# A change to a kernel

A Trainium2 kernel in raw Bass. Each change is traced through the code before it is run; then its result is given, and at the end why.

## The inputs

From the reference program:

~~~python
D_MODEL = 1024
BATCH = 1
SEQ = 1024
DEPTH = 2
DEC_BATCH = 1
DEC_SEQ = 32
PAST_LEN = 256
CHUNK = 64
QBLOCK = 128
HEAD_DIM = 64
N_RET = 6
N_FOX = 6
N_DIFF = 6
DIFF_QK = HEAD_DIM // 2
RET_W = N_RET * HEAD_DIM
FOX_W = N_FOX * HEAD_DIM
DIFF_W = N_DIFF * HEAD_DIM
MIX_W = RET_W + FOX_W + DIFF_W
IN_W = 4 * RET_W + 3 * FOX_W + N_FOX + 3 * DIFF_W
D_FF = 4 * D_MODEL
ROPE_THETA = 10000.0
EPS = 1e-6
FORGET_BIAS = 3.0
kernel_name = 'hybrid_streaming_encoder_step'
_drawn_inputs = setup_inputs
def setup_inputs(seed: int = 0) -> dict:
    key = jax.random.key(seed)
    ks = jax.random.split(key, 32)
    f32 = jnp.float32
    def nrm(k, shape, scale):
        return jax.random.normal(k, shape, f32) * scale
    return {
        'x_prompt': nrm(ks[0], (BATCH, SEQ, D_MODEL), 1.0),
        'x_sample': nrm(ks[1], (DEC_BATCH, DEC_SEQ, D_MODEL), 1.0),
        'cache_fox_k': nrm(ks[2], (DEPTH, DEC_BATCH, PAST_LEN, N_FOX, HEAD_DIM), 1.0),
        'cache_fox_v': nrm(ks[3], (DEPTH, DEC_BATCH, PAST_LEN, N_FOX, HEAD_DIM), 1.0),
        'cache_fox_logf': jax.nn.log_sigmoid(nrm(ks[4], (DEPTH, DEC_BATCH, PAST_LEN, N_FOX), 1.0) + FORGET_BIAS),
        'cache_diff_k': nrm(ks[5], (DEPTH, DEC_BATCH, PAST_LEN, N_DIFF, HEAD_DIM), 1.0),
        'cache_diff_v': nrm(ks[6], (DEPTH, DEC_BATCH, PAST_LEN, N_DIFF, HEAD_DIM), 1.0),
        'state_ret': nrm(ks[7], (DEPTH, DEC_BATCH, N_RET, HEAD_DIM, HEAD_DIM), 0.5),
        'c_prompt': nrm(ks[8], (BATCH, D_MODEL), 1.0),
        'c_sample': nrm(ks[9], (DEC_BATCH, D_MODEL), 1.0),
        'norm1_g': 1.0 + nrm(ks[10], (DEPTH, D_MODEL), 0.05),
        'norm2_g': 1.0 + nrm(ks[11], (DEPTH, D_MODEL), 0.05),
        'w_ada': nrm(ks[12], (DEPTH, D_MODEL, 6 * D_MODEL), D_MODEL ** -0.5),
        'b_ada': nrm(ks[13], (DEPTH, 6 * D_MODEL), 0.02),
        'w_in': nrm(ks[14], (DEPTH, D_MODEL, IN_W), D_MODEL ** -0.5),
        'b_forget': FORGET_BIAS + nrm(ks[15], (DEPTH, N_FOX), 0.1),
        'ret_norm_g': 1.0 + nrm(ks[16], (DEPTH, RET_W), 0.05),
        'ret_norm_b': nrm(ks[17], (DEPTH, RET_W), 0.02),
        'lam_q1': nrm(ks[18], (DEPTH, DIFF_QK), 0.1),
        'lam_k1': nrm(ks[19], (DEPTH, DIFF_QK), 0.1),
        'lam_q2': nrm(ks[20], (DEPTH, DIFF_QK), 0.1),
        'lam_k2': nrm(ks[21], (DEPTH, DIFF_QK), 0.1),
        'diff_norm_g': 1.0 + nrm(ks[22], (DEPTH, DIFF_W), 0.05),
        'w_out': nrm(ks[23], (DEPTH, MIX_W, D_MODEL), MIX_W ** -0.5),
        'w_up': nrm(ks[24], (DEPTH, D_MODEL, D_FF), D_MODEL ** -0.5),
        'w_down': nrm(ks[25], (DEPTH, D_FF, D_MODEL), D_FF ** -0.5),
        'final_g': 1.0 + nrm(ks[26], (D_MODEL,), 0.05),
    }
def setup_inputs(seed=0):
    import zlib
    import numpy as np
    out = dict(_drawn_inputs(seed))
    spreads = {}
    factors = {'cache_fox_logf': 12.008,
     'ret_norm_g': 3.54,
     'ret_norm_b': 8.0,
     'lam_q1': 3.147,
     'lam_q2': 2.898,
     'lam_k2': 5.83,
     'diff_norm_g': 2.706}
    for name, (base, spread) in spreads.items():
        noise = np.random.default_rng([zlib.crc32(name.encode()), seed]).standard_normal(out[name].shape)
        drawn = base * np.exp(spread * noise) if base else spread * noise
        out[name] = __import__('jax').numpy.asarray(drawn.astype(out[name].dtype))
    for name, factor in factors.items():
        out[name] = (out[name] * factor).astype(out[name].dtype)
    return out
~~~

## The kernel

This version passes the check below. Parts that the changes do not touch are left out, as marked.

~~~python
import numpy as np
import concourse.bass as bass
import concourse.mybir as mybir
D, FF, L = 1024, 4096, 2
TP, TS, PAST, CHUNK = 1024, 32, 256, 64
T = TP + TS
KB = D // 128
HD, PAIRS = 64, 3
GW = 352
GROUPS = T // GW
QT = 9
NKEY = T + PAST
# ... lines 13 to 16 left out
PAIR_BASE = [0, 16, 29]
OUT_BASE = [12, 25, 38]
# ... lines 19 to 21 left out
EPS = 1e-6
# ... lines 23 to 25 left out
def rows(t):
    return 128 if t < 8 else TS
# ... lines 28 to 32 left out
def key_products():
    out = []
    for qb in range(2):
        for kt in range(4 * qb + 4):
            q0 = max(128 * kt, 512 * qb)
            out.append((qb, q0, 512 * (qb + 1) - q0, 128 * kt, 128, kt, kt >= 4 * qb, kt == 0, kt == 4 * qb + 3))
    out += [(2, TP, TS, TP, TS, 8, True, True, False), (2, TP, TS, T, 128, 9, False, False, False),
            (2, TP, TS, T + 128, 128, 10, False, False, True)]
    return out
PRODUCTS = key_products()
# ... lines 43 to 50 stand in the diff
    def mark(self, ins):
        ins.then_inc(self.sem, 1)
        self.k += 1
        return self.k
    def link(self, ins):
        self.eng.wait_ge(self.sem, self.mark(ins))
    def wait(self, k):
        self.eng.wait_ge(self.sem, k)
    def restart(self, settle):
        if self.k:
            self.eng.wait_ge(self.sem, self.k)
            settle(self.eng)
            self.eng.sem_clear(self.sem)
            self.k = 0
def build(nc, I, O):
    F32, F32R, BF = mybir.dt.float32, mybir.dt.float32r, mybir.dt.bfloat16
    ALU, ACT, AX = mybir.AluOpType, mybir.ActivationFunctionType, mybir.AxisListType
# ... lines 68 to 79 left out
    h_hi = sb("h_hi", [128, KB * T], F32R)
    h_lo = sb("h_lo", [128, KB * T], F32R)
# ... lines 82 to 90 left out
    head_mean = sb("head_mean", [128, 128])
# ... lines 92 to 96 left out
    consts = sb("consts", [128, 4])
# ... lines 98 to 112 left out
    nm = sb("nm", [128, 9])
    nm_hi = sb("nm_hi", [128, 9], F32R)
    nm_parts = sb("nm_parts", [128, 9, 2])
# ... lines 116 to 131 left out
    kT, e = at("kT", [128, NKEY], F32, region_b)
    qT, e = at("qT", [128, T], F32, e)
    v_tok, e = at("v_tok", [128, 11, 3, HD], F32, e)
    pT, _ = at("pT", [128, 2, 512], F32, e)
    qk_tok, e = at("qk_tok", [128, 2, 256], F32, e)
# ... lines 137 to 144 left out
    stack_k, stack_q = [None, None], [None, None]
    e = own
    for z in range(2):
        stack_k[z], e = at(f"stack_k{z}", [128, NKEY], F32R, e)
        stack_q[z], e = at(f"stack_q{z}", [128, T], F32R, e)
# ... lines 150 to 161 left out
    ps = nc.alloc_psum_tensor("ps", [128, 8, 512], F32)
# ... lines 163 to 165 left out
    passed, const_in, layer_in, act_self, dve_self, pool_hi = S("passed"), S("const_in"), S("layer_in"), S("act_self"), S("dve_self"), S("pool_hi")
# ... lines 167 to 182 left out
    M = []
    for m in range(3):
        names = ["proj", "qk_kept", "v_kept", "turned", "qkT_kept", "o_ps", "o_kept", "stat", "rstd", "normed",
                 "mix_turned", "mix_hi_kept", "mix_lo_kept", "kv_out", "cache_k", "cache_v"]
        names += [["u_ps", "state_kept", "s_ps", "s_kept", "gate_ps", "gate_exp", "gate_kept", "y_pre", "y_gated",
                   "decay_in", "state_in", "state_out"],
# ... lines 189 to 195 stand in the diff
    CONSTS = [(ident[:], "c_ident"), (mean_of[:], "c_mean"), (ident_bf[:], "c_ident_bf"), (mask_bf[:], "c_mask"),
              (sel[:], "c_sel"), (head_mean[:], "c_head_mean"), (rope_r[:], "c_rope_r"), (rope_d[:], "c_rope_d"), (kw_t[:], "c_kw"), (qw_t[:], "c_qw"),
              (cd_t[:], "c_cd"), (consts[:], "c_consts"), (final_g[:], "final_g"), (x[:], "x"), (cond[:], "c")]
    LAYER = [(ada_bias[:], "b_ada"), (norm_g[:], "norm_g"), (vec[:], "vec"), (bias_f[:], "b_forget"), (lam_v[:], "lam"),
             (lam_c[:], "c_lam")]
    def settle(e):
        e.sem_inc(passed, 1)
    def from_layer(name, li):
        src = I[name][ds(li, 1)]
        dims = "abcdef"[:len(src.shape) - 1]
        return src.rearrange(f"o {' '.join(dims)} -> (o {dims[0]}) {' '.join(dims[1:])}")
    def pair_ap(a, n):
        src = a[ds(n, 1)]
# ... lines 209 to 214 left out
    with nc.Block() as block:
# ... lines 216 to 233 left out
        def _(pool):
            pool.sem_inc(raw_used, PRIME - 1)
            def split(li, u, uc, slot, width, used):
# ... lines 237 to 239 left out
                pool.tensor_copy(w_hi[:, slot, 0:width], raw[:, uc % 2, 0:width]).then_inc(pool_hi, 1)
                pool.wait_ge(pool_hi, 1)
                pool.sem_clear(pool_hi)
                pool.tensor_tensor(w_lo[:, slot, 0:width], raw[:, uc % 2, 0:width], w_hi[:, slot, 0:width].bitcast(F32),
# ... lines 244 to 249 stand in the diff
                for m in range(3):
                    slots += [0, 1, 2, 0][:UNITS[m]] * PAIRS + [0, 1] * (OUT_UNITS // 2)
                for u, slot in enumerate(slots):
# ... lines 253 to 258 stand in the diff
                        used_after[0] = li * NU + r * 2 + (MLP_BASE + s + 1)
                        split(li, li * (NU // 2) + r + (MLP_BASE // 2 + 1), s, s, UNIT,
                              li * NU + r * 2 + (MLP_BASE + s - 1 + 1))
        @block.tensor
        def _(pe):
            mm = nc.tensor.matmul
            turn = nc.tensor.transpose
# ... lines 266 to 302 left out
            def pairs(m, li):
# ... lines 304 to 306 left out
                with pe.Fori(0, PAIRS) as j:
                    n = li * PAIRS + j
                    ub = li * NU + j * UNITS[m] + PAIR_BASE[m]
                    def turn_qk(t):
                        r, bank = rows(t), 4 + t % 2
                        if t == 0 and m == 0:
                            pe.wait_ge(s["mix_hi_kept"], n * 3 + 1)
                            pe.wait_ge(s["mix_lo_kept"], n * 3 + 1)
# ... lines 315 to 320 stand in the diff
                        turn(ps[:, bank, 128:128 + r], qk_tok[0:r, t % 2, 128:256], ident[0:r, 0:r]).then_inc(s["turned"], 1)
                    pe.wait_ge(w_ready, ub + 3)
                    for t in range(QT):
                        if t >= 2:
                            pe.wait_ge(s["qk_kept"], n * 9 + (t - 1))
                            pe.wait_ge(s["v_kept"], n * 9 + (t - 1))
# ... lines 327 to 333 stand in the diff
                        if t:
                            turn_qk(t - 1)
                    pe.wait_ge(s["proj"], n * 9 + 9)
                    pe.sem_inc(w_used, 3)
                    turn_qk(8)
                    pe.wait_ge(s["qkT_kept"], n * 9 + 9)
# ... lines 340 to 352 left out
            def retention(s, n, ub):
# ... lines 354 to 371 left out
                for i in range(18):
# ... lines 373 to 381 left out
                    bank = 6 + i % 2
# ... lines 383 to 394 left out
                for g in range(GROUPS):
                    for k in range(KB):
                        for w, low in PASSES:
                            last = mm(ps[:, g, 0:GW], w[:, 0, k * 128:(k + 1) * 128],
                                      (h_lo if low else h_hi)[:, k * T + g * GW:k * T + (g + 1) * GW],
                                      start=(k == 0 and w is w_hi and not low), stop=(k == KB - 1 and low == 1))
                    last.then_inc(s["gate_ps"], 1)
# ... lines 402 to 458 stand in the diff
                def score(a, i):
# ... lines 460 to 465 stand in the diff
                    settle(pe)
                    diagonal = diagonal and not (qb == 2 and m == 2)
                    todo = operands(a, True)
                    for y, (sk, sq_, rk) in enumerate(todo):
                        last = mm(ps[0:kr, 4 + g % 2, 0:w], sk[0:rk, k0:k0 + kr], sq_[0:rk, q0:q0 + w], start=(y == 0),
# ... lines 471 to 475 left out
                    last.then_inc(s["st"], 1)
                def weigh(a, i):
                    qb, q0, w, k0, kr, vt, diagonal, first, end = PRODUCTS[i]
                    g, o, h = a * NP + i, 3 * a + qb, head_of(m, a)
                    if first and o >= 2:
                        pe.wait_ge(s["blocked"], n * (NC * 3) + (o - 1))
                    pe.wait_ge(s["exped"], n * (NC * NP) + (g + 1))
                    settle(pe)
# ... lines 484 to 509 stand in the diff
                c = li * 3 + m
                settle(pe)
                with pe.Fori(0, 2) as r:
                    for s in range(2):
                        pe.wait_ge(w_ready, li * NU + r * 2 + (OUT_BASE[m] + s + 1))
# ... lines 515 to 526 left out
            def forget(li):
# ... lines 528 to 544 left out
                for b in range(2):
                    for t in range(4 * b + 4):
                        c0 = max(128 * t, 512 * b)
# ... lines 548 to 614 left out
        def _(act):
# ... lines 616 to 624 left out
            act.sem_inc(M[2]["rstd_kept"], 1)
# ... lines 626 to 655 left out
            def norm(li, c, which, p):
# ... lines 657 to 659 left out
                for g in range(GROUPS):
# ... lines 661 to 665 left out
                    for k in range(KB):
                        act.wait_ge(tn_ready, c * 24 + (g * KB + k + 1))
                        for a, b, q in segments(g):
                            last = A(h_hi[:, k * T + a:k * T + b], tn[:, k % 2, a - g * GW:b - g * GW], ACT.Identity,
                                     bias=mod[:, shift + k, q:q + 1])
                        last.then_inc(hi_ready, 1)
                done()
            def pairs(m, li):
# ... lines 674 to 676 left out
                if m:
                    fixed, none = consts[:, 3:4], consts[:, 2:3]
                    for z in ((1,) if m == 1 else (0, 1)):
                        own_.mark(A(stack_k[z][96:128, :], none[96:128].to_broadcast([32, NKEY]), ACT.Identity,
                                    bias=fixed[96:128]))
                    if m == 1:
                        own_.mark(A(stack_q[1][64:96, :], none[64:96].to_broadcast([32, T]), ACT.Identity,
                                    bias=fixed[64:96]))
                    own_.restart(settle)
                settle(act)
                with act.Fori(0, PAIRS) as j:
                    n = li * PAIRS + j
                    def turned(t):
                        r, c0 = rows(t), 128 * t
# ... lines 691 to 696 stand in the diff
                        if t == 0:
                            if m:
                                act.wait_ge(s["kv_out"], n * (STORES[m] * 16) + 1)
                                act.wait_ge(s["mix_lo_kept"], n * 3 + 1)
# ... lines 701 to 703 left out
                                act.dma_start(states[:, 17, :], pair_ap(I["state"], n)).then_inc(s["state_in"], 16)
                            else:
                                act.dma_start(kT[:, T:NKEY], pair_ap(I["cache_k"][m - 1], n)).then_inc(s["cache_k"], 16)
# ... lines 707 to 713 stand in the diff
                    turned(8)
                    if m:
                        act.wait_ge(s["qkT_kept"], n * 9 + 9)
                        act.dma_start(pair_ap(O["k"][m - 1], n), kT[:, 0:T]).then_inc(s["kv_out"], 16)
                        act.wait_ge(s["v_kept"], n * 9 + 9)
                        for h in range(2):
                            act.dma_start(pair_ap(O["v_p"][m - 1], n)[:, :, 64 * h:64 * h + 64],
                                          v_tok[:, 0:8, 2 * h, :]).then_inc(s["kv_out"], 16)
                        act.dma_start(pair_ap(O["v_s"][m - 1], n).rearrange("p (h d) -> p h d", h=2),
                                      v_tok[0:TS, 8, 0:3:2, :]).then_inc(s["kv_out"], 16)
# ... lines 724 to 729 left out
                    if m == 0:
                        act.wait_ge(s["stat"], n + 1)
                        own_.link(A(st2[:], st1[:], ACT.Ln, bias=eps, scale=1.0 / HD))
                        A(st2[:], st2[:], ACT.Exp, bias=zero, scale=-0.5).then_inc(s["rstd"], 1)
                    if m == 0:
                        for g in range(GROUPS):
# ... lines 736 to 739 left out
                            A(z, z, ACT.Exp, bias=zero, scale=-1.0).then_inc(s["gate_exp"], 1)
                    for i, (bank, c0, w) in enumerate(((4, 0, 512), (5, 512, 512), (3, 1024, 32)) if m == 0 else ()):
                        act.wait_ge(s["mix_turned"], n * 3 + (i + 1))
                        settle(act)
                        if m == 0:
# ... lines 745 to 747 left out
                            A(mix_hi[:, ds(j * T + c0, w)], sq_r[:, c0:c0 + w], ACT.Copy).then_inc(s["mix_hi_kept"], 1)
                    own_.restart(settle)
                if m:
                    act.wait_ge(s["kv_out"], (li + 1) * (PAIRS * STORES[m] * 16) + 1)
# ... lines 752 to 793 stand in the diff
                    if g >= 2:
                        act.wait_ge(s["pv"], n * (NC * NP) + (g - 1))
                    act.wait_ge(s["st"], n * (NC * NP) + (g + 1))
                    A(pT[0:kr, g % 2, 0:w], ps[0:kr, 4 + g % 2, 0:w], ACT.Exp, bias=zero[0:kr]).then_inc(s["exped"], 1)
                def inverse(a, qb):
                    o, h = 3 * a + qb, head_of(m, a)
                    act.wait_ge(s["pv"], n * (NC * NP) + (a * NP + BLOCK_END[qb] + 1))
                    if m == 2 and a % 2:
                        dst = kT
                        if qb == 0:
                            act.wait_ge(s["kv_out"], (n + 1) * (STORES[m] * 16) + 1)
# ... lines 805 to 841 stand in the diff
                        act.wait_ge(s["blocked"], (n + 1) * (NC * 3))
                    else:
                        act.wait_ge(s["scaled"], n * 3 + (g + 1))
                    settle(act)
                    A(mix_hi[:, ds(j * T + g * GW, GW)], qT[:, g * GW:(g + 1) * GW],
                      ACT.Copy).then_inc(s["mix_hi_kept"], 1)
            def forget(li):
# ... lines 849 to 855 left out
                A(fe[:], fe[:], ACT.Ln, bias=one[0:6]).then_inc(f_ln, 1)
# ... lines 857 to 862 left out
            def mlp(li):
                begin(act, li, 10)
                settle(act)
                with act.Fori(0, MLP_CHUNKS) as f:
                    n = li * MLP_CHUNKS + f
                    for b in range(FB):
                        for g in range(GROUPS):
# ... lines 870 to 877 left out
                            A(act_hi[:, b * T + g * GW:b * T + (g + 1) * GW], relu_b[:, i % 2, :], ACT.Square,
                              bias=zero).then_inc(up_hi, 1)
# ... lines 880 to 912 left out
        def _(dve):
# ... lines 914 to 922 left out
                dve.sem_inc(M[m]["mix_lo_kept"], 1)
# ... lines 924 to 956 left out
            def norm(li, c, which, p):
                begin(dve, li, p)
                shift = 24 * which
                def scaled(i):
# ... lines 961 to 984 left out
            def rotate(m, t, bank):
                half = 32 if m == 0 else 16
                r = rows(t)
                tab = rope_r if m == 0 else rope_d
                tmp = rope_tmp
                G = 256 // (2 * half)
                src = ps[0:r, bank, 0:256].rearrange("p (g s d) -> p g s d", g=G, s=2)
                dst = qk_tok[0:r, t % 2, :].rearrange("p (g s d) -> p g s d", g=G, s=2)
                both = tmp[0:r, 0:256].rearrange("p (g s d) -> p g s d", g=G, s=2)
                t2 = tmp[0:r, 256:384].rearrange("p (g d) -> p g d", g=G)
                t1 = tmp[0:r, 384:512].rearrange("p (g d) -> p g d", g=G)
                cos = tab[0:r, t, 0, :].unsqueeze(1).to_broadcast([r, G, half])
                sin = tab[0:r, t, 1, :].unsqueeze(1).to_broadcast([r, G, half])
                own_.mark(v.tensor_tensor(both[:, :, 0, :], src[:, :, 0, :], cos, ALU.mult))
                own_.mark(v.tensor_tensor(both[:, :, 1, :], src[:, :, 1, :], cos, ALU.mult))
                own_.mark(v.tensor_tensor(t2, src[:, :, 1, :], sin, ALU.mult))
                link(v.tensor_tensor(t1, src[:, :, 0, :], sin, ALU.mult))
                own_.mark(v.tensor_tensor(dst[:, :, 0, :], both[:, :, 0, :], t2, ALU.subtract))
                return v.tensor_tensor(dst[:, :, 1, :], both[:, :, 1, :], t1, ALU.add)
            def pairs(m, li):
# ... lines 1005 to 1013 left out
                with dve.Fori(0, PAIRS) as j:
                    n = li * PAIRS + j
                    if m == 1:
                        v.tensor_copy(sel_pair[:], sel[:, ds(j * 2, 2), :]).then_inc(s["sel_kept"], 1)
                    for t in range(QT):
                        r = rows(t)
# ... lines 1020 to 1028 stand in the diff
                            else:
                                link(last)
                                for h in range(2):
                                    last = v.tensor_scalar(o_tok[0:r, t, 64 * h:64 * h + 64],
                                                           qk_tok[0:r, t % 2, 128 + 64 * h:192 + 64 * h],
                                                           kw_t[0:r, t // 8, ds(j * 2 + h, 1)], None, ALU.mult)
                                last.then_inc(s["qk_kept"], 1)
# ... lines 1036 to 1042 left out
            def retention(s, n, j):
# ... lines 1044 to 1064 left out
                for i in range(18):
                    t, h = divmod(i, 2)
                    r = rows(t)
                    if i + 1 < 18:
                        decayed(i + 1)
# ... lines 1070 to 1114 stand in the diff
                    dst = (kT if m == 2 and a % 2 else qT)[64 * h:64 * h + 64, c0:c0 + w]
                    y = qT[64 * h:64 * h + 64, c0:c0 + w]
                    dve.wait_ge(s["inverse"], n * (NC * 3) + (o + 1))
                    last = v.tensor_tensor(dst, ps[64 * h:64 * h + 64, 6 + o % 2, 0:w], dst, ALU.mult)
                    if m == 2 and a % 2:
# ... lines 1120 to 1145 stand in the diff
                    dve.wait_ge(s["o_kept"], n * 18 + 18)
                    o = o_tok[:].rearrange("p t (h d) -> p (t h) d", h=2)
                    sqs = sq_r[:].rearrange("p (a d) -> p a d", d=64)
                    link(v.tensor_reduce(st3[:], o, AX.X, ALU.add))
# ... lines 1150 to 1152 left out
                    v.tensor_reduce(st1[:], sqs, AX.X, ALU.add).then_inc(s["stat"], 1)
                    dve.wait_ge(s["rstd"], n + 1)
                    v.tensor_tensor(o, o, st2[:].unsqueeze(2).to_broadcast([128, 18, 64]), ALU.mult).then_inc(s["normed"], 1)
# ... lines 1156 to 1159 left out
                    for i, (bank, c0, w) in enumerate(((4, 0, 512), (5, 512, 512), (3, 1024, 32))):
                        y = sq_r[:, c0:c0 + w]
                        dve.wait_ge(s["y_pre"], n * 3 + (i + 1))
                        if i == 0:
                            own_.wait(own_.k)
                        v.tensor_tensor(y, y, gate[:, c0:c0 + w], ALU.mult).then_inc(s["y_gated"], 1)
# ... lines 1166 to 1224 left out
            def mlp(li):
                begin(dve, li, 10)
                settle(dve)
                with dve.Fori(0, MLP_CHUNKS) as f:
                    n = li * MLP_CHUNKS + f
                    for b in range(FB):
                        for g in range(GROUPS):
# ... lines 1232 to 1237 left out
                            c0 = b * T + g * GW
# ... lines 1239 to 1260 left out
            for g in range(GROUPS):
                dve.wait_ge(rb_ready, 2 * L * 3 + g + 1)
                for k in range(KB):
# ... lines 1264 to 1270 stand in the diff
    def rope(half):
        inv = f(10000.0) ** (-np.arange(half, dtype=f) / f(half))
        ang = pos[:, None] * inv[None, :]
# ... lines 1274 to 1293 left out
    consts = np.tile(np.array([[EPS, 1.0, 0.0, 0.0]]), (128, 1))
# ... lines 1295 to 1351 left out
def kernel(**inputs):
# ... lines 1353 to 1356 left out
    I = {n: nc.dram_tensor(f"in_{n}", a.shape, mybir.dt.from_np(a.dtype), kind="ExternalInput").ap()
# ... lines 1358 to 1367 left out
    parts = []
# ... lines 1369 to 1379 left out
~~~

## The check

Each version is built for the chip and then run in the instruction-level simulator with its race detector on. The run must end, and the outputs must be finite and agree with the reference within bounds. A version can fail by a data race, a semaphore race, a deadlock, NaN or inf, wrong values, a read of memory that it has not written, or a refusal by the build. The simulator fills memory that was never written with NaN and refuses most reads of bytes that still belong to an earlier tile.

## Change 1, to the kernel above

~~~diff
--- before.py
+++ after.py
@@ -43,8 +43,18 @@
 NP = len(PRODUCTS)
 BLOCK_END = [i for i, p in enumerate(PRODUCTS) if p[8]]
 COMPONENTS = [0, 2, 4]
-STEPS = [0, 13, 11]
-STEPS_AT = {5: [0, 1], 6: [2, 3], 7: [4], 8: [5], 9: [6], 10: [7], 11: [8], 14: [9, 10]}
+ROW_STEPS = [0, 1, 2, 3, 4, "turn 0", 5, 6, 7, 8, "turn 1"]
+STEPS = [[], ["gates 0", "gates 1"] + ROW_STEPS, ROW_STEPS]
+TURNED_TILES = [range(0, 4), range(4, 9)]
+STEP_AT = [3, 4, 5, 6, 7, 8, 9, 10, 11, 12]
+STORES = [0, 4, 4]
+PROJ_BANK = [6, 0, 0]
+MS_BANK = [6, 7, 4]
+EARLY = [0, 1, 2]
+Q_CHUNKS = [(0, 384), (384, 768), (768, T)]
+K_CHUNKS = [(0, 384), (384, 768), (768, NKEY)]
+def split_count(m, a, c):
+    return c * EARLY[m] + a + 1 if a < EARLY[m] else a * 3 + c + 1
 class Chain:
     def __init__(self, eng, sem):
         self.eng, self.sem, self.k = eng, sem, 0
@@ -189,7 +199,7 @@
                   ["step", "step_used", "k_high", "q_high", "copies", "low", "parts", "st", "exped", "pv", "inverse",
                    "blocked", "framed", "sel_kept"],
                   ["step", "step_used", "k_high", "q_high", "copies", "low", "parts", "st", "exped", "pv", "inverse",
-                   "blocked", "framed", "squared", "ms", "rstd_kept", "scaled"]][m]
+                   "blocked", "framed", "at_zero", "fixed", "squared", "ms", "rstd_kept", "scaled"]][m]
         M.append({n: S(f"m{m}_{n}") for n in names})
     def head_of(m, a):
         return a if m == 1 else a // 2
@@ -244,6 +254,19 @@
                                    ALU.subtract).then_inc(w_ready, 1)
                 pool.wait_ge(w_ready, li * NU + u + 1 if isinstance(u, int) else used_after[0])
                 pool.sem_inc(raw_used, 1)
+            def repeat(n, a):
+                s = M[2]
+                for c in range(3):
+                    if c == 0:
+                        pool.wait_ge(s["qkT_kept"], n * 9 + 9)
+                        pool.wait_ge(s["cache_k"], (n + 1) * 16)
+                        pool.wait_ge(s["st"], n * (4 * NP) + (a - 1) * NP)
+                    row_k, row_q = {2: (32, 0), 3: (64, 32)}[a]
+                    (k0, k1), (q0, q1) = K_CHUNKS[c], Q_CHUNKS[c]
+                    settle(pool)
+                    pool.tensor_copy(stack_k[a % 2][row_k:row_k + 32, k0:k1], kT[32 * a:32 * a + 32, k0:k1])
+                    pool.tensor_copy(stack_q[a % 2][row_q:row_q + 32, q0:q1],
+                                     qT[32 * a:32 * a + 32, q0:q1]).then_inc(s["copies"], 1)
             used_after = [None]
             with pool.Fori(0, L) as li:
                 slots = []
@@ -253,6 +276,9 @@
                     before = [v for v in range(u) if slots[v] == slot]
                     last = before[-1] + 1 if before else 0
                     split(li, u, u, slot, UNIT, li * NU + (last + 1))
+                    if u >= PAIR_BASE[2] and u < OUT_BASE[2] and (u - PAIR_BASE[2]) % 3 == 2:
+                        for a in (2, 3):
+                            repeat(li * PAIRS + (u - PAIR_BASE[2]) // 3, a)
                 settle(pool)
                 with pool.Fori(0, 4 * MLP_CHUNKS) as r:
                     for s in range(2):
@@ -315,6 +341,8 @@
                         if t >= 2:
                             pe.wait_ge(s["qkT_kept"], n * 9 + (t - 1))
                         pe.wait_ge(s["qk_kept"], n * 9 + (t + 1))
+                        if t == 0 and m == 2:
+                            pe.wait_ge(s["rstd_kept"], n * 3 + 1)
                         if r < 128:
                             settle(pe)
                         turn(ps[:, bank, 0:r], qk_tok[0:r, t % 2, 0:128], ident[0:r, 0:r])
@@ -327,7 +355,7 @@
                         r = rows(t)
                         for k in range(KB):
                             for w, low in PASSES:
-                                last = mm(ps[0:r, 6 + t % 2, 0:384], (h_lo if low else h_hi)[:, k * T + 128 * t:k * T + 128 * t + r],
+                                last = mm(ps[0:r, PROJ_BANK[m] + t % 2, 0:384], (h_lo if low else h_hi)[:, k * T + 128 * t:k * T + 128 * t + r],
                                           w[:, :, k * 128:(k + 1) * 128],
                                           start=(k == 0 and w is w_hi and not low), stop=(k == KB - 1 and low == 1))
                         last.then_inc(s["proj"], 1)
@@ -402,57 +430,58 @@
                 pe.wait_ge(s["gate_ps"], n * 3 + 3)
                 pe.sem_inc(w_used, 1)
             def attention(m, s, n):
-                NC, NS = COMPONENTS[m], STEPS[m]
+                NC, NS = COMPONENTS[m], len(STEPS[m])
                 pe.wait_ge(s["cache_k"], (n + 1) * 16)
                 pe.wait_ge(s["cache_v"], (n + 1) * 32)
                 pe.wait_ge(s["framed"], n + 1)
                 if m == 1:
                     pe.wait_ge(s["sel_kept"], n + 1)
-                else:
-                    pe.wait_ge(s["rstd_kept"], n * 3 + 1)
+                pe.wait_ge(s["mix_lo_kept"], n * 3 + 1)
                 def operands(a, shifted):
                     if m == 1:
                         return [(stack_k[0], stack_q[0], 128), (stack_k[1], stack_q[1], 98 if shifted else 96)]
                     return [(stack_k[a % 2], stack_q[a % 2], 98 if shifted else 96)]
                 def step(a, k):
-                    base = (n * NC + a) * NS
                     pair = a * NS + k
                     bank = 2 * (pair % 2)
+                    what = STEPS[m][k]
                     if pair >= 2:
                         pe.wait_ge(s["step_used"], n * (NC * NS) + (pair - 1))
-                    if k == 0:
-                        for name in ("k_high", "q_high", "copies", "low"):
-                            pe.wait_ge(s[name], n * NC + (a + 1))
-                    k -= NS - 11
-                    if k < 0:
+                    if what in ("gates 0", "gates 1"):
                         settle(pe)
-                        for c0, w in ((0, 512), (512, 512)) if k == -2 else ((1024, NKEY - 1024),):
+                        for c0, w in ((0, 512), (512, 512)) if what == "gates 0" else ((1024, NKEY - 1024),):
                             last = mm(ps[64:96, bank + c0 % 1024 // 512, 0:w], sel_pair[0:96, a, :], cum_bf[0:96, c0:c0 + w],
                                       start=True, stop=True)
-                    elif k < 9:
-                        r = rows(k)
-                        k0, nk = (0, 128 * (k + 1)) if k < 8 else (TP, TS + PAST)
-                        if m == 1 and k == 0:
+                    elif what in range(9):
+                        r = rows(what)
+                        k0, nk = (0, 128 * (what + 1)) if what < 8 else (TP, TS + PAST)
+                        if what % 3 == 0:
+                            for name in ("k_high", "q_high", "copies", "low"):
+                                pe.wait_ge(s[name], n * (NC * 3) + split_count(m, a, what // 3))
+                            if a == 3:
+                                pe.wait_ge(s["at_zero"], n * 3 + (what // 3 + 1))
+                        if m == 1 and what == 0:
                             pe.wait_ge(s["step_used"], n * (NC * NS) + (a * NS + 2))
                         settle(pe)
                         for b in range((nk + 511) // 512):
                             w = min(512, nk - 512 * b)
-                            diagonal = (k // 4 == b and k < 8) or (k == 8 and m == 1)
+                            diagonal = (what // 4 == b and what < 8) or (what == 8 and m == 1)
                             todo = operands(a, False)
                             for y, (sk, sq_, rk) in enumerate(todo):
-                                last = mm(ps[0:r, bank + b, 0:w], sq_[0:rk, 128 * k:128 * k + r],
+                                last = mm(ps[0:r, bank + b, 0:w], sq_[0:rk, 128 * what:128 * what + r],
                                           sk[0:rk, k0 + 512 * b:k0 + 512 * b + w], start=(y == 0),
                                           stop=(y == len(todo) - 1 and not diagonal), skip_group_check=True)
                             if diagonal:
-                                d0 = 128 * (k % 4) if k < 8 else 0
+                                d0 = 128 * (what % 4) if what < 8 else 0
                                 last = mm(ps[0:r, bank + b, d0:d0 + r], ident_bf[0:r, 0:r], mask_bf[0:r, m - 1, 0:r],
                                           start=False, stop=True, skip_group_check=True)
                     else:
-                        pe.wait_ge(s["parts"], n * NC + (a + 1))
+                        z = int(what[-1])
+                        pe.wait_ge(s["parts"], n * (NC * 2) + (a * 2 + z + 1))
                         settle(pe)
-                        for t in range(8) if k == 9 else (8,):
+                        for t in TURNED_TILES[z]:
                             r = rows(t)
-                            c0 = 128 * (t % 8)
+                            c0 = 128 * (t - 4 * z)
                             last = mm(ps[96:98, bank + c0 // 512, c0 % 512:c0 % 512 + r], nm_parts[0:r, t, :],
                                       ident[0:r, 0:r], start=True, stop=True, skip_group_check=True)
                     last.then_inc(s["step"], 1)
@@ -460,6 +489,10 @@
                     qb, q0, w, k0, kr, vt, diagonal, first, end = PRODUCTS[i]
                     g = a * NP + i
                     if i == 0:
+                        pe.wait_ge(s["step_used"], n * (NC * NS) + (a * NS + STEPS[m].index("turn 0") + 1))
+                        if a == 3:
+                            pe.wait_ge(s["fixed"], n + 1)
+                    elif i == BLOCK_END[0] + 1:
                         pe.wait_ge(s["step_used"], n * (NC * NS) + (a + 1) * NS)
                     if g >= 2:
                         pe.wait_ge(s["exped"], n * (NC * NP) + (g - 1))
@@ -484,26 +517,25 @@
                     c0 = q0 - (512 * qb if qb < 2 else TP)
                     mm(ps[:, 6 + o % 2, c0:c0 + w], v_flat[0:kr, vt, HD * h:HD * h + 128], pT[0:kr, g % 2, 0:w],
                        start=first, stop=end, skip_group_check=True).then_inc(s["pv"], 1)
-                if m == 2:
-                    for k in range(NS):
-                        step(0, k)
                 for a in range(NC):
-                    if m == 1:
-                        for k in range(NS):
+                    if m == 1 or a == 0:
+                        for k in range(NS - 1):
                             step(a, k)
                     score(a, 0)
                     for i in range(NP):
                         if i + 1 < NP:
                             score(a, i + 1)
+                        if i == 1:
+                            step(a, NS - 1)
                         if m == 2 and a + 1 < NC:
-                            for k in STEPS_AT.get(i, ()):
-                                step(a + 1, k)
+                            for k, at_ in enumerate(STEP_AT):
+                                if at_ == i:
+                                    step(a + 1, k)
                         weigh(a, i)
-                pe.wait_ge(s["blocked"], (n + 1) * (NC * 3))
                 if m == 2:
                     for g in range(GROUPS):
                         pe.wait_ge(s["squared"], n * 3 + (g + 1))
-                        mm(ps[:, g, 0:GW], head_mean[:], pT[:, g % 2, 0:GW], start=True,
+                        mm(ps[:, MS_BANK[g], 0:GW], head_mean[:], pT[:, g % 2, 0:GW], start=True,
                            stop=True).then_inc(s["ms"], 1)
             def out_proj(m, li):
                 begin(pe, li, [3, 6, 8][m])
@@ -691,6 +723,11 @@
                         act.wait_ge(s["turned"], n * 9 + (t + 1))
                         A(qT[:, c0:c0 + r], ps[:, 4 + t % 2, 0:r], ACT.Copy, scale=scale)
                         A(kT[:, c0:c0 + r], ps[:, 4 + t % 2, 128:128 + r], ACT.Copy).then_inc(s["qkT_kept"], 1)
+                        if t % 3 == 2:
+                            act.wait_ge(s["qkT_kept"], n * 9 + (t + 1))
+                            for a in range(EARLY[m]):
+                                for part in range(3):
+                                    high(m, s, n, a, t // 3, part)
                     for t in range(QT):
                         r = rows(t)
                         act.wait_ge(s["proj"], n * 9 + (t + 1))
@@ -707,7 +744,7 @@
                                 for h in range(2):
                                     act.dma_start(v_tok[:, 9:11, 2 * h, :], pair_ap(I["cache_v"][m - 1], n)[
                                         :, :, 64 * h:64 * h + 64]).then_inc(s["cache_v"], 16)
-                        A(v_tok[0:r, t, 0:3:2, :], ps[0:r, 6 + t % 2, 256:384].rearrange("p (h d) -> p h d", h=2),
+                        A(v_tok[0:r, t, 0:3:2, :], ps[0:r, PROJ_BANK[m] + t % 2, 256:384].rearrange("p (h d) -> p h d", h=2),
                           ACT.Copy).then_inc(s["v_kept"], 1)
                         if t:
                             turned(t - 1)
@@ -752,42 +789,35 @@
                 else:
                     act.wait_ge(s["state_out"], (li + 1) * (PAIRS * 32) + 1)
                 done()
+            def high(m, s, n, a, c, part):
+                NC = COMPONENTS[m]
+                (k0, k1), (q0, q1) = K_CHUNKS[c], Q_CHUNKS[c]
+                if m == 1:
+                    b, w = 64 * a, 64
+                    sk, sq_ = stack_k[0], stack_q[0]
+                    twice_k, twice_q = stack_k[1][0:64, k0:k1], stack_q[0][64 - b:128 - b, q0:q1]
+                else:
+                    b, w = 32 * a, 32
+                    sk, sq_ = stack_k[a % 2], stack_q[a % 2]
+                    z, y = 32 * ((a + 2) % 3), 32 * ((a + 1) % 3)
+                    twice_k, twice_q = sk[z:z + 32, k0:k1], sq_[y:y + 32, q0:q1]
+                if part == 0:
+                    if a >= EARLY[m] and c == 0:
+                        act.wait_ge(s["st"], n * (NC * NP) + (a - EARLY[m] + 1) * NP)
+                    if a == 0 and c == 2:
+                        act.wait_ge(s["cache_k"], (n + 1) * 16)
+                    A(sk[b:b + w, k0:k1], kT[b:b + w, k0:k1], ACT.Copy).then_inc(s["k_high"], 1)
+                    if a == 3:
+                        A(sk[0:32, k0:k1], kT[96:128, k0:k1], ACT.Copy)
+                elif part == 1:
+                    A(sq_[b:b + w, q0:q1], qT[b:b + w, q0:q1], ACT.Copy).then_inc(s["q_high"], 1)
+                    if a == 3:
+                        A(sq_[0:32, q0:q1], qT[96:128, q0:q1], ACT.Copy).then_inc(s["at_zero"], 1)
+                else:
+                    A(twice_k, kT[b:b + w, k0:k1], ACT.Copy)
+                    A(twice_q, qT[b:b + w, q0:q1], ACT.Copy).then_inc(s["copies"], 1)
             def attention(m, s, n, j):
-                NC, NS = COMPONENTS[m], STEPS[m]
-                def high(a, part):
-                    if m == 1:
-                        b, w = 64 * a, 64
-                        sk, sq_ = stack_k[0], stack_q[0]
-                        twice_k, twice_q = stack_k[1][0:64, :], stack_q[0][64 - b:128 - b, :]
-                    else:
-                        b, w = 32 * a, 32
-                        sk, sq_ = stack_k[a % 2], stack_q[a % 2]
-                        z = 32 * ((a + 2) % 3) if a < 3 else 64
-                        y = 32 * ((a + 1) % 3) if a < 3 else 32
-                        twice_k, twice_q = sk[z:z + 32, :], sq_[y:y + 32, :]
-                    if part == 0:
-                        back = 1 if m == 1 else 2
-                        if a >= back:
-                            act.wait_ge(s["st"], n * (NC * NP) + (a - back + 1) * NP)
-                        if a == 0:
-                            act.wait_ge(s["cache_k"], (n + 1) * 16)
-                            act.wait_ge(s["qkT_kept"], n * 9 + 9)
-                        A(sk[b:b + w, :], kT[b:b + w, :], ACT.Copy).then_inc(s["k_high"], 1)
-                    elif part == 1:
-                        A(sq_[b:b + w, :], qT[b:b + w, :], ACT.Copy).then_inc(s["q_high"], 1)
-                    elif part == 2:
-                        A(twice_k, kT[b:b + w, :], ACT.Copy)
-                        last = A(twice_q, qT[b:b + w, :], ACT.Copy)
-                        if m == 1 or a < 3:
-                            last.then_inc(s["copies"], 1)
-                        else:
-                            own_.link(last)
-                    elif m == 2 and a == 3:
-                        A(sk[0:32, :], kT[96:128, :], ACT.Copy)
-                        A(sq_[0:32, :], qT[96:128, :], ACT.Copy)
-                        act.wait_ge(s["low"], n * NC + (a + 1))
-                        A(sk[96:98, :], consts[96:98, 2:3].to_broadcast([2, NKEY]), ACT.Identity,
-                          bias=consts[96:98, 3:4]).then_inc(s["copies"], 1)
+                NC = COMPONENTS[m]
                 def exps(a, i):
                     qb, q0, w, k0, kr, vt, diagonal, first, end = PRODUCTS[i]
                     g = a * NP + i
@@ -805,37 +835,43 @@
                     else:
                         dst = qT
                     if qb == 0:
-                        act.wait_ge(s["low"], n * NC + min(a + m, NC))
-                        act.wait_ge(s["copies"], n * NC + min(a + m, NC))
+                        act.wait_ge(s["low"], n * (NC * 3) + 3 * min(a + m, NC))
+                        act.wait_ge(s["copies"], n * (NC * 3) + 3 * min(a + m, NC))
+                        if m == 2 and a == 2:
+                            act.wait_ge(s["at_zero"], n * 3 + 3)
                     c0, w = ((0, 512), (512, 512), (TP, TS))[qb]
                     d = dst[64 * h:64 * h + 64, c0:c0 + w]
                     own_.link(A(d, ps[64 - 64 * h:128 - 64 * h, 6 + o % 2, 0:w], ACT.Ln, bias=zero[0:64]))
                     A(d, d, ACT.Exp, bias=zero[64 * h:64 * h + 64], scale=-1.0).then_inc(s["inverse"], 1)
-                for part in range(3):
-                    high(0, part)
                 for a in range(NC):
                     for i in range(NP):
                         exps(a, i)
-                        if m == 2 and a + 1 < NC and 1 <= i <= 4:
-                            high(a + 1, i - 1)
+                        if m == 2 and EARLY[m] <= a + 1 < NC and i < 6:
+                            high(m, s, n, a + 1, i // 2, i % 2)
+                        if a + 1 == 3 and i == 8:
+                            act.wait_ge(s["low"], n * (NC * 3) + 12)
+                            A(stack_k[1][96:98, :], consts[96:98, 2:3].to_broadcast([2, NKEY]), ACT.Identity,
+                              bias=consts[96:98, 3:4]).then_inc(s["fixed"], 1)
                         if i - 1 in BLOCK_END:
                             inverse(a, BLOCK_END.index(i - 1))
                     inverse(a, 2)
                     if m == 1 and a == 0:
-                        for part in range(3):
-                            high(1, part)
+                        for c in range(3):
+                            for part in range(3):
+                                high(m, s, n, 1, c, part)
                 if m == 2:
                     for g in range(GROUPS):
                         if g == 0:
+                            act.wait_ge(s["blocked"], n * (NC * 3) + (NC * 3 - 1))
+                        if g == 2:
                             act.wait_ge(s["blocked"], (n + 1) * (NC * 3))
-                        if g == 2:
                             act.wait_ge(s["ms"], n * 3 + 1)
                         A(pT[:, g % 2, 0:GW], qT[:, g * GW:(g + 1) * GW], ACT.Square,
                           bias=zero).then_inc(s["squared"], 1)
                     for g in range(GROUPS):
                         act.wait_ge(s["ms"], n * 3 + (g + 1))
                         r = kT[:, g * GW:(g + 1) * GW]
-                        own_.link(A(r, ps[:, g, 0:GW], ACT.Ln, bias=eps))
+                        own_.link(A(r, ps[:, MS_BANK[g], 0:GW], ACT.Ln, bias=eps))
                         A(r, r, ACT.Exp, bias=zero, scale=-0.5).then_inc(s["rstd_kept"], 1)
                 for g in range(GROUPS):
                     if m == 1:
@@ -1020,9 +1056,14 @@
                         dve.wait_ge(s["proj"], n * 9 + (t + 1))
                         dve.wait_ge(s["v_kept"], n * 9 + (t + 1))
                         if m == 1:
-                            v.tensor_copy(qk_tok[0:r, t % 2, :], ps[0:r, 6 + t % 2, 0:256]).then_inc(s["qk_kept"], 1)
+                            if t in (4, 7):
+                                low(m, s, n, 0, t // 3 - 1)
+                            v.tensor_copy(qk_tok[0:r, t % 2, :], ps[0:r, PROJ_BANK[m] + t % 2, 0:256]).then_inc(s["qk_kept"], 1)
                         else:
-                            last = rotate(m, t, 6 + t % 2)
+                            if m == 2 and t in (4, 7):
+                                for a in range(2):
+                                    low(m, s, n, a, t // 3 - 1)
+                            last = rotate(m, t, PROJ_BANK[m] + t % 2)
                             if m == 2:
                                 last.then_inc(s["qk_kept"], 1)
                                 dve.wait_ge(s["qk_kept"], n * 9 + (t + 1))
@@ -1070,45 +1111,50 @@
                     dve.wait_ge(s["o_ps"], n * 18 + (i + 1))
                     v.tensor_scalar(o_tok[0:r, t, 64 * h:64 * h + 64], ps[0:r, 6 + i % 2, 0:64],
                                     qw_t[0:r, ds(j * 2 + h, 1)], None, ALU.mult).then_inc(s["o_kept"], 1)
+            def low(m, s, n, a, c):
+                NC = COMPONENTS[m]
+                (k0, k1), (q0, q1) = K_CHUNKS[c], Q_CHUNKS[c]
+                if m == 1:
+                    b, w = 64 * a, 64
+                    sk, sq_ = stack_k[0], stack_q[0]
+                    low_k, low_q = sk[64 - b:128 - b, k0:k1], stack_q[1][0:64, q0:q1]
+                else:
+                    b, w = 32 * a, 32
+                    sk, sq_ = stack_k[a % 2], stack_q[a % 2]
+                    z, y = (32 * ((a + 2) % 3), 32 * ((a + 1) % 3)) if a < 3 else (64, 32)
+                    low_k, low_q = sk[y:y + 32, k0:k1], sq_[z:z + 32, q0:q1]
+                dve.wait_ge(s["k_high"], n * (NC * 3) + split_count(m, a, c))
+                v.tensor_tensor(low_k, kT[b:b + w, k0:k1], sk[b:b + w, k0:k1].bitcast(F32), ALU.subtract)
+                dve.wait_ge(s["q_high"], n * (NC * 3) + split_count(m, a, c))
+                v.tensor_tensor(low_q, qT[b:b + w, q0:q1], sq_[b:b + w, q0:q1].bitcast(F32), ALU.subtract).then_inc(s["low"], 1)
             def attention(m, s, n, j):
-                NC, NS = COMPONENTS[m], STEPS[m]
+                NC, NS = COMPONENTS[m], len(STEPS[m])
                 dve.sem_inc(s["framed"], 1)
-                def low(a):
-                    if m == 1:
-                        b, w = 64 * a, 64
-                        sk, sq_ = stack_k[0], stack_q[0]
-                        low_k, low_q = sk[64 - b:128 - b, :], stack_q[1][0:64, :]
-                    else:
-                        b, w = 32 * a, 32
-                        sk, sq_ = stack_k[a % 2], stack_q[a % 2]
-                        z = 32 * ((a + 2) % 3) if a < 3 else 64
-                        y = 32 * ((a + 1) % 3) if a < 3 else 32
-                        low_k, low_q = sk[y:y + 32, :], sq_[z:z + 32, :]
-                    dve.wait_ge(s["k_high"], n * NC + (a + 1))
-                    v.tensor_tensor(low_k, kT[b:b + w, :], sk[b:b + w, :].bitcast(F32), ALU.subtract)
-                    dve.wait_ge(s["q_high"], n * NC + (a + 1))
-                    v.tensor_tensor(low_q, qT[b:b + w, :], sq_[b:b + w, :].bitcast(F32), ALU.subtract).then_inc(s["low"], 1)
                 def step(a, k):
                     pair = a * NS + k
+                    what = STEPS[m][k]
                     src = psf[:, 1024 * (pair % 2):1024 * (pair % 2) + 1024]
+                    if a >= EARLY[m] and what in (0, 3, 6):
+                        low(m, s, n, a, what // 3)
                     dve.wait_ge(s["step"], n * (NC * NS) + (pair + 1))
-                    k -= NS - 11
-                    if k < 0:
-                        c0, w = (0, 1024) if k == -2 else (1024, NKEY - 1024)
+                    if what in ("gates 0", "gates 1"):
+                        c0, w = (0, 1024) if what == "gates 0" else (1024, NKEY - 1024)
                         last = v.tensor_copy(stack_k[1][64:96, c0:c0 + w], src[64:96, 0:w])
-                    elif k < 9:
-                        r = rows(k)
-                        nk = 128 * (k + 1) if k < 8 else TS + PAST
-                        last = v.tensor_reduce(nm[0:r, k:k + 1], src[0:r, 0:nk], AX.X, ALU.max, negate=True)
+                    elif what in range(9):
+                        r = rows(what)
+                        nk = 128 * (what + 1) if what < 8 else TS + PAST
+                        last = v.tensor_reduce(nm[0:r, what:what + 1], src[0:r, 0:nk], AX.X, ALU.max, negate=True)
                     else:
-                        c0, w = (0, 1024) if k == 9 else (TP, TS)
+                        c0, w = (0, 512) if what == "turn 0" else (512, 512 + TS)
                         last = v.tensor_copy(stack_q[1 if m == 1 else a % 2][96:98, c0:c0 + w], src[96:98, 0:w])
                     last.then_inc(s["step_used"], 1)
-                    if k == 8:
+                    if what in (3, 8):
+                        z = slice(0, 4) if what == 3 else slice(4, 9)
                         dve.wait_ge(s["step_used"], n * (NC * NS) + (pair + 1))
-                        link(v.tensor_copy(nm_hi[:], nm[:]))
-                        own_.mark(v.tensor_copy(nm_parts[:, :, 0], nm_hi[:].bitcast(F32)))
-                        v.tensor_tensor(nm_parts[:, :, 1], nm[:], nm_hi[:].bitcast(F32), ALU.subtract).then_inc(s["parts"], 1)
+                        link(v.tensor_copy(nm_hi[:, z], nm[:, z]))
+                        own_.mark(v.tensor_copy(nm_parts[:, z, 0], nm_hi[:, z].bitcast(F32)))
+                        v.tensor_tensor(nm_parts[:, z, 1], nm[:, z], nm_hi[:, z].bitcast(F32),
+                                        ALU.subtract).then_inc(s["parts"], 1)
                 def block(a, qb):
                     o, h = 3 * a + qb, head_of(m, a)
                     c0, w = ((0, 512), (512, 512), (TP, TS))[qb]
@@ -1120,26 +1166,20 @@
                         link(last)
                         last = v.scalar_tensor_tensor(y, dst, lam_n[64 * h:64 * h + 64], y, ALU.mult, ALU.add)
                     last.then_inc(s["blocked"], 1)
-                low(0)
-                if m == 2:
-                    for k in range(NS):
-                        step(0, k)
+                for a in range(EARLY[m]):
+                    low(m, s, n, a, 2)
                 for a in range(NC):
-                    if m == 1:
-                        if a:
-                            low(a)
-                        for k in range(NS):
+                    if m == 1 or a == 0:
+                        for k in range(NS - 1):
                             step(a, k)
-                    elif a + 1 < NC:
-                        low(a + 1)
+                    step(a, NS - 1)
+                    ahead = range(NS - 1) if m == 2 and a + 1 < NC else ()
+                    for k in ahead[:3]:
+                        step(a + 1, k)
                     block(a, 0)
-                    if m == 2 and a + 1 < NC:
-                        for k in range(9):
-                            step(a + 1, k)
+                    for k in ahead[3:]:
+                        step(a + 1, k)
                     block(a, 1)
-                    if m == 2 and a + 1 < NC:
-                        for k in range(9, NS):
-                            step(a + 1, k)
                     block(a, 2)
             def post(m, s, n, j):
                 if m == 0:
@@ -1264,7 +1304,6 @@
                     xs = x[:, k * T + g * GW:k * T + (g + 1) * GW]
                     v.scalar_tensor_tensor(xs, xs, final_g[:, k:k + 1], rb[:, g % 2, :], ALU.mult, ALU.mult).then_inc(
                         y_ready, 1)
-STORES = [0, 4, 4]
 def tables():
     f = np.float32
     pos = np.concatenate([np.arange(TP), PAST + np.arange(TS), np.zeros(96)]).astype(f)
~~~

### Trace

1. Hunks in order.
   - Constants: `STEPS` becomes lists; `STEP_AT`, `PROJ_BANK`, `MS_BANK`, `EARLY`, the chunk tables and `split_count` appear, and `STORES` moves up.
   - Semaphores: m=2 gains `at_zero` and `fixed`.
   - Pool: `repeat` copies kT/qT into stack_k/stack_q for a=2,3 and increments `copies`.
   - PE: `turn_qk(0)` waits `rstd_kept` for m=2. The projection moves to banks 0/1 for m=1 and m=2. Row steps wait per chunk, "turn" is split in two, `score` waits change, the `blocked` wait before the mean-square matmuls goes, and those matmuls use banks 6, 7, 4.
   - Act: `high` works per chunk, partly inside `turned`. `fixed` is added, and the waits around Square change.
   - DVE: `low` works per chunk, nm is split in halves, and `block` and `step` are reordered.

2. Counts for m=2. For a=0,1, `split_count` gives c*2+a+1: 1,2 then 3,4 then 5,6. For a=2 it gives 7..9 and for a=3 10..12. Act issues `high` chunk by chunk with a inside the chunk, so `k_high` and `q_high` agree. `low` on DVE runs chunk 0 at t=4, chunk 1 at t=7 and chunk 2 at the start of attention, in the same order. For m=1, a=0 gives 1..3 and a=1 gives 4..6. The numbers agree.

3. `copies` has two incrementing engines. Can a wait for 5 or 6 be met by Pool's increments? Pool waits `st >= n*(4*NP) + (a-1)*NP`, which for a=2 is all 15 scores of component 0. The third score already needs `exped` from Act, and Act issues exps only after `high(1, 2, 2)`. Pool's 7 therefore follows Act's 6. For the next pair, `inverse(2,0)` waits `copies` 12 before Act goes on. Ordered both ways.

4. Pool's rows. For a=2, (32, 0) equals 32*((a+2)%3)=32 and 32*((a+1)%3)=0. For a=3, (64, 32) matches `low`'s z and y with the roles exchanged, leaving the low halves in the other strips. The stacks are overwritten after component a-2's scores, by the `st` wait. The sources kT/qT rows 64..127 are first overwritten by the inverses for a=2 (qT) and a=3 (kT), each after `copies` 12. Pool sits after the pair's third unit, and PE needs only `ub + 3` to project that pair, so Pool's wait blocks no weight that this pair needs.

5. Does the `fixed` wait deadlock? At a=2, i==8 Act waits `low` 12. That needs DVE to reach `low(3,2)` before step "6" (index 7), after step "5" (index 6), which PE issues at i=9. Before it PE does weigh(8), needing exp 8, and score(10), needing the exps through 8. Both are done. DVE's preceding block(2,0) needs inverse(2,0), which Act issues at i=4. The highs for a=3 fall at i=0..5. The wait is met.

6. Rows 96:98 for a=3. "turn 0" writes `stack_q[1][96:98, 0:512]` after low chunks 0 and 1 (q 0..768) have read rows 96..127. Chunk 2 starts at 768, and "turn 1" (512..1056) comes after it. Score a=3 waits `fixed`. Nothing is lost.

7. Turn halves. TURNED_TILES[1] is 4..8, with c0 = 0,128,256,384,512, so t=8 falls in bank+1, column 0. DVE copies 544 columns to 512..1055. Scores 0..3 read q below 512 and wait for "turn 0". Score 4 waits for (a+1)*NS, and PE issues it at i=3, after "turn 1" at i=1. nm columns 0:4 and 4:9 are rewritten for a+1 only after DVE has waited for the corresponding PE turn. Consistent.

8. Projection banks 0/1. The last reader there in the preceding pair is DVE's `step`. PE waited `step_used` (a+1)*NS at score 4 of the last component, so the bank is free. `turn_qk` for m=2 reuses bank 4 after `rstd_kept >= n*3 + 1`. With the initial increment, that means all three Ln/Exp of the preceding pair.

9. Early splits. Act writes the stacks inside the next pair's projection without an `st` wait when a < EARLY. The `turned` increment behind them comes from a PE instruction issued after all the preceding pair's scores. The PSUM page of the Trainium skill says matmuls start and complete in program order, so those reads are over. kT's cache columns are covered by the `cache_k` wait at a=0, c=2.

10. Mean-square banks, with `pe.wait_ge(s["blocked"], (n + 1) * (NC * 3))` removed. The matmuls are `mm(ps[:, MS_BANK[g], 0:GW], ...)` after `squared >= n*3 + g+1`. The attention outputs sit in bank `6 + o % 2`: o=10 in bank 6, o=11 (a=3, qb=2) in bank 7.
    - g=0, bank 6: Act waits `blocked >= n*12 + 11` before its Square, so block o=10 has read bank 6. This closes.
    - g=1, bank 7: which wait orders DVE's block(3,2) before this matmul? Act's branches are `if g == 0` (11) and `if g == 2` (12), with nothing for g=1. Square g=1 increments `squared` to n*3+2 with `blocked` known only to be 11. PE then writes bank 7, columns 0..351, all partitions.
    - DVE's block(3,2) does `v.tensor_tensor(dst, ps[64 * h:64 * h + 64, 6 + o % 2, 0:w], dst, ALU.mult)` with h=1, o=11, w=32: bank 7, partitions 64..127, columns 0..31. It waits only for `inverse` 12, and its `blocked` increment to 12 is consumed first at g=2.

11. Is there another path? Act's own read of bank 7 in `inverse(3, 2)` precedes the Squares on Act and is covered. DVE's read is a third party: no later DVE signal reaches PE before ms g=1. `squared` comes from Act, whose last knowledge of DVE is 11. `mix_lo_kept` and `rstd_kept` are not awaited there. The qT columns of Square g=1 (352..703) miss block(3,2)'s 1024..1055, so the omitted wait is harmless for SBUF only. The removed PE wait would have guarded PSUM.

12. g=2 uses bank 4 after the full `blocked` wait, and its last score reader is covered by `exped`. Only g=1 is open.

13. Weighing. PE's write to bank 7 and DVE's read of it are unordered in every m=2 pair. By timing the 32-column DVE read would probably finish first, so values may come out right, but a race detector needs an order and none is printed. The PSUM page also makes two engines in one bank and quadrant at once an error. No deadlock or semaphore fault was found ahead of it. The forecast is a data race on PSUM bank 7 between block(3,2) and the second mean-square matmul.

Verdict before the run: it fails with a data race (chance of passing: 6 in 100).

### Result

The version deadlocked.

~~~text
DeadlockException: Deadlock detected!
simulate(): machine quiescent with 7 timeline(s) still parked — deadlock:
  Core 0: ACT waits for DVE, DVE waits for ACT.
  The program has branches, so an instruction said to be still to come may never run.
  Core 0: ACT is stuck at I-6741 (EventSemaphore, just before kernel.py:844): m2_low (Sem238) is 7 and must be >= 9. DVE I-9051 (TensorTensor, kernel.py:1129) adds 1 on each pass of its loop, and DVE is stuck in that loop at I-9274; 11 more instructions would add to it.
  Core 0: DVE is stuck at I-9274 (TensorTensor, kernel.py:1164): m2_inverse (Sem243) is 3 and must be >= 4. ACT I-6642 (Activation, kernel.py:845) adds 1 on each pass of its loop, and ACT is stuck in that loop at I-6741; 11 more instructions would add to it.
  Core 0: PL is stuck at I-693 (EventSemaphore, just before kernel.py:267): m2_st (Sem240) is 22 and must be >= 30. PE I-3591 (Matmult, kernel.py:507) adds 1 on each pass of its loop, and PE is stuck in that loop at I-3910; 59 more instructions would add to it.
  Core 0: PE is stuck at I-3910 (EventSemaphore, just before kernel.py:518): m2_exped (Sem241) is 20 and must be >= 21. ACT I-6613 (Activation, kernel.py:827) adds 1 on each pass of its loop, and ACT is stuck in that loop at I-6741; 59 more instructions would add to it.
  Core 0: SP is stuck at I-10187 (FusedRegOps, just before kernel.py:241): raw_used (Sem117) is 34 and must be >= 35. PL I-260 (EventSemaphore, just before kernel.py:250) adds 1 on each pass of its loop, and PL is stuck in that loop at I-693; 43 more instructions would add to it.
~~~

## Trying a fix

ACT stands in `inverse(1, 0)` at i=4: `m2_exped` is 20, and `3 * min(a + m, NC)` asks `low` for 9 with 7 reached. DVE runs `low(2, 1)` and `low(2, 2)` only after `block(1, 0)`, which waits for `inverse` 4. `high` for chunk 2, part 1 also comes at i=5. The reordered DVE loop and chunked splits set this off against an unchanged horizon. a=1 overwrites kT rows 0..63 alone, so 6 suffices. a=2 has the same cycle at 12, and ACT's own `at_zero` 3 comes at i=5. Columns 0..511 need chunks 0 and 1 only: 11, `at_zero` 2, and `low(3, 1)` before `block(2, 0)`; chunk 2 belongs to qb=1. Step 10's bank 7 gap is closed by waiting at g=1.

~~~diff
--- before.py
+++ after.py
@@ -835,9 +835,10 @@
                     else:
                         dst = qT
-                    if qb == 0:
-                        act.wait_ge(s["low"], n * (NC * 3) + 3 * min(a + m, NC))
-                        act.wait_ge(s["copies"], n * (NC * 3) + 3 * min(a + m, NC))
+                    if qb < 2:
+                        seen = 3 * (a + 1) if m == 1 else 6 * (a // 2 + 1) - (1 if a == 2 and qb == 0 else 0)
+                        act.wait_ge(s["low"], n * (NC * 3) + seen)
+                        act.wait_ge(s["copies"], n * (NC * 3) + seen)
                         if m == 2 and a == 2:
-                            act.wait_ge(s["at_zero"], n * 3 + 3)
+                            act.wait_ge(s["at_zero"], n * 3 + (qb + 2))
                     c0, w = ((0, 512), (512, 512), (TP, TS))[qb]
                     d = dst[64 * h:64 * h + 64, c0:c0 + w]
@@ -864,6 +865,7 @@
                         if g == 0:
                             act.wait_ge(s["blocked"], n * (NC * 3) + (NC * 3 - 1))
+                        if g == 1:
+                            act.wait_ge(s["blocked"], (n + 1) * (NC * 3))
                         if g == 2:
-                            act.wait_ge(s["blocked"], (n + 1) * (NC * 3))
                             act.wait_ge(s["ms"], n * 3 + 1)
                         A(pT[:, g % 2, 0:GW], qT[:, g * GW:(g + 1) * GW], ACT.Square,
@@ -1175,8 +1177,8 @@
                     step(a, NS - 1)
                     ahead = range(NS - 1) if m == 2 and a + 1 < NC else ()
-                    for k in ahead[:3]:
+                    for k in ahead[:4]:
                         step(a + 1, k)
                     block(a, 0)
-                    for k in ahead[3:]:
+                    for k in ahead[4:]:
                         step(a + 1, k)
                     block(a, 1)
~~~

At a=2, i=4 the highs for chunks 0 and 1 are issued, and DVE reaches `low(3, 1)` once PE has issued step index 2 at i=5, which needs only the exps through 4. `inverse(2, 0)` then passes, and `block(2, 0)` follows step index 3. The later `fixed` wait is reachable, and `low` 12 precedes `inverse(2, 1)`. The move holds `block` until PE's i=6, which needs no block of this component. A hidden race in the early splits remains the main risk. Chance of passing: 77 in 100.

The patched version failed with a data race.

~~~text
RaceCondition: Serialization hazard (Pool instruction with Q7 core 0 reading SBUF partitions 96-111 then Pool instruction with Q7 core 6 reading SBUF partitions 96-111): the earlier instruction is Pool instruction #81 and engine Pool is only synchronized with Pool instructions through #75 when the current instruction issues; two Q7 cores both reading, or both writing, the same 16 SBUF partitions at the same time can corrupt data and hang the Pool engine (seen on trn2 hardware). Make the Pool engine wait for the earlier instruction's completion before it issues the current one.
Earlier instruction:
I-701 :  PL TensorCopy out=[dt.float32r@stack_q1_115_set+34560:[[1056, 32], [1, 288]]] in=[dt.float32@qT_101_set+102144:[[1056, 32], [1, 288]]]  update:S[m2_copies]++1
Current instruction:
[cut]
~~~

### A second try, on top of the first

The first try's deadlock no longer shows; a fault that it hid does. I-701 writes `stack_q1` at byte offset 34560, 32 rows and 288 columns: `repeat`'s last q copy, a=3, c=2. Its input starts at partition 96, so core 0 reads 96-111. The current instruction is cut off, but its core 6 on those partitions fits an operand starting at 0, likely `split`'s next full-height copy. Pool is synchronized through #75; the six `copies` increments of `repeat` would reach #81. `split` waits on `w_ready` after its work, whereas the new `repeat` waits for none of its own. A repair can make Pool wait for `copies`: component a's last increment is `n * 12 + 3 * (a + 1)`, 9 for a=2, 12 for a=3. The end of `repeat` covers both calls and whatever follows.

~~~diff
--- before.py
+++ after.py
@@ -268,4 +268,5 @@
                     pool.tensor_copy(stack_q[a % 2][row_q:row_q + 32, q0:q1],
                                      qT[32 * a:32 * a + 32, q0:q1]).then_inc(s["copies"], 1)
+                pool.wait_ge(s["copies"], n * 12 + 3 * (a + 1))
             used_after = [None]
             with pool.Fori(0, L) as li:
~~~

ACT gives the first six increments of a pair and Pool the next six, so 9 and 12 are reached by Pool's own copies and the wait cannot deadlock. The next pair's ACT increments follow the copies wait of 12 in `inverse`, so they are ordered after the counted ones. Within `repeat` overlapping rows stay on the same core. What remains is a race later in the pair, such as in the early splits or the mean-square banks. Chance of passing: 80 in 100.

The patched version passed the check.

The run confirms the two patches together; it tested no hunk alone, and the patched version was not run on a chip. The cycle and the Pool hazard are cured, not quieted. Two figures of the second try are wrong. The offset 34560 counts elements, not bytes: 32 * 1056 + 768 is row 32, column 768. One call of `repeat` makes six copies, but only its three q copies increment `copies`. The wait for 9 after `repeat` with a=2 is redundant, since Pool's next `st` wait is met only after PE has waited for `copies` 9. The qb=1 waits outside a=2 ask for counts already awaited at qb=0 and add no order. `ahead[:4]` in place of `ahead[:3]` is needed at a=2 alone, so for a=0 and a=1 it adds more order than needed. Given up are the overlap of Square g=1 with `block(3, 2)` and `block(a, 0)` ahead of step 3.

## Why change 1 failed

The rule comes from the code: a wait must not need an increment that the other engine issues only after waiting for something this engine issues after the wait, nor one that the same engine issues later. Before the change DVE called the whole of `low(a + 1)` before `block(a, 0)`, and ACT had issued its parts by i=4, so the same horizon was safe. A chip would hang too: the PSUM page of the Trainium skill calls the ScalarE and VectorE queues strict FIFO.

The second fault has another rule. The skill's GPSIMD page says that consecutive Pool instructions are no barrier between the Q7 cores. Cores are counted from an operand's start partition, so two instructions can have different cores both reading, or both writing, the same 16 partitions, and Pool then needs a wait for the earlier one's completion or an explicit drain. Before the change the printed Pool code did only full-height work, with the same core on each strip.

The trace in hindsight. Step 5 went wrong: "DVE's preceding block(2,0) needs inverse(2,0), which Act issues at i=4. … The wait is met." It took `inverse(2, 0)` to run once issued, without running the waits inside it. Step 3 had even noted the companion `copies` 12 wait. No step ran `inverse(1, 0)`. Printing `3 * min(a + m, NC)` for a=0..3 beside the `ahead[:3]` split shows 6, 9, 12, 12 demanded against 6, 7, 10 and 12 lows issued before `block(a, 0)`: short at a=1 and at a=2. Step 13's "No deadlock" falls with it.

Step 4 checked which rows Pool copies and when, but not which Q7 core serves them or what Pool runs next.

The race of steps 10 and 11 was never reported, since the failing version stopped earlier and the first try mended it before a run could reach it; the printed code supports it. The patched version orders bank 7 by the full `blocked` wait at g=1.

To carry over. When a split is cut into chunks spread around a consumer block, tabulate for each component the increments the engine has issued before that block against the count the partner's unchanged wait now demands, and run every wait inside a helper before calling it done. When Pool gets new copies at another start partition, ask which core serves each strip before and after.
